# A change to a kernel

A Trainium2 kernel in raw Bass. Each change is traced through the code before it is run; then its result is given, and at the end why.

## The inputs

From the reference program:

~~~python
D_MODEL = 1024
BATCH = 1
SEQ = 256
DEPTH = 2
EPS = 1e-6
ROPE_THETA = 10000.0
D_FF = 2816
GDN_HEADS = 4
GDN_DK = 128
GDN_DV = 128
GDN_CONV = 4
GDN_CHUNK = 64
RET_HEADS = 4
RET_DK = 64
RET_DV = 128
RET_CHUNK = 64
DIL_HEADS = 4
DIL_DH = 128
DIL_PATTERNS = ((128, 1), (512, 4), (2048, 16))
DIFF_HEADS = 4
DIFF_DK = 64
DIFF_DV = 128
Q_BLOCK = 128
GDN_QK_W = GDN_HEADS * GDN_DK
GDN_V_W = GDN_HEADS * GDN_DV
GDN_CONV_W = 2 * GDN_QK_W + GDN_V_W
RET_QK_W = RET_HEADS * RET_DK
RET_V_W = RET_HEADS * RET_DV
IN0_SPLITS = (GDN_CONV_W, GDN_V_W, GDN_HEADS, GDN_HEADS, RET_QK_W, RET_QK_W, RET_V_W, RET_V_W)
IN0_W = sum(IN0_SPLITS)
MIX0_W = GDN_V_W + RET_V_W
DIL_W = DIL_HEADS * DIL_DH
DIFF_QK_W = DIFF_HEADS * 2 * DIFF_DK
DIFF_V_W = DIFF_HEADS * DIFF_DV
IN1_SPLITS = (DIL_W, DIL_W, DIL_W, DIFF_QK_W, DIFF_QK_W, DIFF_V_W)
IN1_W = sum(IN1_SPLITS)
MIX1_W = DIL_W + DIFF_V_W
N_EVEN = (DEPTH + 1) // 2
N_ODD = DEPTH // 2
MIX_WIDTH = 1024
A_GROUPS = 4
CHUNK = 128
def setup_inputs(seed=0):
    out = dict(first_inputs(seed))
    for name, value in second_inputs(seed + 1).items():
        if name != "x":
            out[name + "_2"] = value
    return out
def setup_inputs(seed=0):
    import zlib
    import numpy as np
    out = dict(_drawn_inputs(seed))
    spreads = {}
    factors = {'l1_lambda_k1': 8.271,
     'l1_lambda_k2': 7.46,
     'sgu_ln_b_2': 3.824,
     'rwkv_w2_2': 3.825,
     'nsa_cmp_pos_k_2': 8.0,
     'moe_router_b_2': 4.307,
     'l0_ffn2_norm': 2.779,
     'l1_ffn2_norm': 2.936,
     'rwkv_k_k_2': 2.763,
     'rwkv_gn_b_2': 3.156,
     'nsa_cmp_pos_v_2': 2.91,
     'l1_ffn1_norm': 4.294,
     'l1_mix_norm': 3.362,
     'l1_diff_norm': 3.317}
    for name, (base, spread) in spreads.items():
        noise = np.random.default_rng([zlib.crc32(name.encode()), seed]).standard_normal(out[name].shape)
        drawn = base * np.exp(spread * noise) if base else spread * noise
        out[name] = jnp.asarray(drawn.astype(out[name].dtype))
    for name, factor in factors.items():
        out[name] = (out[name] * factor).astype(out[name].dtype)
    return out
~~~

## The kernel

This version passes the check below. Parts that the changes do not touch are left out, as marked.

~~~python
import math
from contextlib import ExitStack
import numpy as np
import concourse.bass as bass
from concourse import mybir
F32 = mybir.dt.float32
F32R = mybir.dt.float32r
BF16 = mybir.dt.bfloat16
ACT = mybir.ActivationFunctionType
ALU = mybir.AluOpType
AX = mybir.AxisListType
P = 128
SEQ, D_MODEL, D_FF = 256, 1024, 2816
TT = SEQ // P
KT = D_MODEL // P
EXPERTS, D_EXPERT = 8, 1408
EPS = 1e-6
STEP = 3 * D_MODEL
COLS = STEP // KT
# ... lines 20 to 26 left out
NETWORK = [("ffn", 0), ("delta", 1), ("ffn", 2), ("ffn", 3), ("attention", 4), ("ffn", 5), ("final", 0),
           ("rwkv", 6), ("ffn", 7), ("sparse", 8), ("moe", 9), ("final", 1)]
FF_STEPS, EXPERT_STEPS = D_FF // P, D_EXPERT // P
OUT_STEPS = -(-D_MODEL // COLS)
# ... lines 31 to 34 left out
STEPS = {"ffn": FF_STEPS, "moe": EXPERTS * EXPERT_STEPS + 1, "final": 0, "delta": DELTA_T + DELTA_K + OUT_STEPS,
# ... lines 36 to 39 left out
        self.at, self.width = {}, 0
# ... lines 41 to 56 left out
class Progress:
    def __init__(self, marks, sem, name):
        self.marks, self.sem, self.name, self.n = marks, sem, name, 0
    def __call__(self, label=None):
# ... lines 61 to 66 left out
class Stage:
    def __init__(self, marks, sems, name):
        self.tensor, self.vector, self.scalar, self.pool = (
            sems.setdefault(f"{name}_{e}", Progress(marks, None, f"{name}_{e}"))
            for e in ("tensor", "vector", "scalar", "pool"))
STAGES = ("norm", "ffn", "delta", "attention", "rwkv", "sparse", "moe", "proj", "inverse")
def network_kernel(nc, x_in, stream, columns_in, rows_in, tables_in, gains_in, out, marks):
    ctx = ExitStack()
    with ctx:
        def sb(name, shape):
            return ctx.enter_context(nc.sbuf_tensor(name, shape, F32))
        def sem(name):
            return ctx.enter_context(nc.semaphore(name))
        ring = sb("ring", [P, SLOTS, STEP])
        X = sb("X", [P, TT, D_MODEL])
        hT_hi, hT_lo = (ctx.enter_context(nc.sbuf_tensor(n, [P, KT, SEQ], F32R)) for n in ("hT_hi", "hT_lo"))
        O = sb("O", [P, TT, D_MODEL])
# ... lines 84 to 87 left out
        rms = sb("rms", [P, TT])
        rstd = sb("rstd", [P, TT])
        rstd_f = sb("rstd_f", [P, TT])
        rstd_diag = O[:, 0, 0:TT * P].rearrange("p (t c) -> p t c", t=TT)
        rstd_row = sb("rstd_row", [P, SEQ])
        warm = sb("warm", [P, 1])
        psum = ctx.enter_context(nc.psum_tensor("psum", [P, 8, 512], F32))
        class Arena:
            def __enter__(self):
                self.own, self.taken = ExitStack(), 0
                return self
            def __exit__(self, *error):
                self.own.close()
            def __call__(self, name, shape, dtype=F32):
                self.taken += 4 * math.prod(shape[1:])
                return self.own.enter_context(nc.sbuf_tensor(name, shape, dtype))
            def beyond_split(self, name):
                left = 4 * 4 * STEP - self.taken
                if left > 0:
                    self(name, [P, left // 4])
        with Arena() as take:
            w_hi, w_lo = (take(n, [P, 2, STEP], F32R) for n in ("w_hi", "w_lo"))
            silu, gated = (take(n, [P, 2, SEQ]) for n in ("silu", "gated"))
            act_hi, act_lo = (take(n, [P, 2, SEQ], F32R) for n in ("act_hi", "act_lo"))
            gain_row = take("gain_row", [P, D_MODEL])
            fT_hi, fT_lo = (take(n, [P, KT, SEQ], F32R) for n in ("fT_hi", "fT_lo"))
        def col(name):
            return columns[:, COLUMN[name]]
        def row(name):
            return rows[:, ROW[name]]
        def table(name):
            return tables[:, TABLE[name]]
        def wide(ap, n):
            return ap.unsqueeze(len(ap.shape)).to_broadcast(list(ap.shape) + [n])
        def over(ap, n):
            return ap.unsqueeze(1).to_broadcast([ap.shape[0], n, ap.shape[1]])
        ident, ones = table("ident"), table("ones")
        eps, ln_eps, gn_eps, two_eps = (table("eps")[:, i:i + 1] for i in range(4))
# ... lines 126 to 128 left out
        hi_last_ready = sem("hi_last_ready")
        lo_ready = sem("lo_ready")
        lo_last_ready = sem("lo_last_ready")
# ... lines 132 to 135 left out
        ffn_silu_ready = sem("ffn_silu_ready")
        ffn_gated = sem("ffn_gated")
        row_loaded = sem("gain_row_loaded")
        ffn_act_ready = sem("ffn_act_ready")
        stored = sem("out_stored")
        progress = {}
# ... lines 142 to 144 left out
        for name, one in progress.items():
            one.sem = sem(name)
        first_loaded, loaded = progress["first_loaded"].sem, progress["loaded"].sem
        norm, ffn, delta, attn = (stages[n] for n in ("norm", "ffn", "delta", "attention"))
        rwkv, sparse, moe, proj, inverse = (stages[n] for n in ("rwkv", "sparse", "moe", "proj", "inverse"))
        def after(label):
            name, n = marks.get(label, ("norm_tensor", 1))
            return progress[name].sem, n
        bank_of, bank_order = {}, []
        def open_bank(pe, label):
            n = len(bank_order)
            bank_of[label] = n % 8
            bank_order.append(label)
            if n >= 8 and bank_order[n - 8] is not None:
                pe.wait_ge(*after(f"used {bank_order[n - 8]}"))
            return psum[:, n % 8, :]
# ... lines 161 to 169 left out
        def bank(label):
            return psum[:, bank_of[label], :]
        first_step, total = [], 0
        for kind, _ in NETWORK:
            first_step.append(total)
            total += STEPS[kind]
        moe_first = total - sum(STEPS[kind] for kind, _ in NETWORK if kind == "moe")
# ... lines 177 to 180 left out
        def split_hi(act, g, gv, parts=range(3), freed=None):
# ... lines 182 to 191 left out
        def split_lo(dve, g, gv, parts=range(2)):
            k = in_ring(g, g)[0]
            for i in parts:
                dve.wait_ge(hi_ready, 2 * gv + i + 1)
                dve.tensor_tensor(part(w_lo, g, i), ring[:, k, i * PART:(i + 1) * PART], part(w_hi, g, i).bitcast(F32), ALU.subtract) \
                   .then_inc(lo_ready, 1)
        def split_lo_last(pool, g, gv):
            k = in_ring(g, g)[0]
            pool.wait_ge(hi_last_ready, gv + 1)
            pool.tensor_tensor(part(w_lo, g, 2), ring[:, k, 2 * PART:STEP], part(w_hi, g, 2).bitcast(F32), ALU.subtract) \
                .then_inc(lo_last_ready, 1)
# ... lines 203 to 205 left out
        def three_passes(pe, out_, w, x, first, last):
            pe.matmul(out_, w[0], x[0], start=first, stop=False, skip_group_check=True)
            pe.matmul(out_, w[0], x[1], start=False, stop=False, skip_group_check=True)
            return pe.matmul(out_, w[1], x[0], start=False, stop=last, skip_group_check=True)
        idle_w = ident.bitcast(BF16)[:, 0:P]
        idle_x = ident.bitcast(BF16).unsqueeze(1).to_broadcast([P, 2, 2 * P])
        def keep_warm(pe, bank_, n):
            for _ in range(n):
                pe.matmul(bank_.rearrange("p (o c) -> p o c", o=2), idle_w, idle_x, start=True, stop=True, skip_group_check=True)
# ... lines 215 to 228 left out
        def gain_of(n):
            return columns[:, KT * NETWORK[n][1]:KT * (NETWORK[n][1] + 1)]
# ... lines 231 to 245 left out
        def norm_turned_scalar(act, n):
            for t, q in places(KT, range(TT)):
                act.wait_ge(*after(f"norm {n} turn {t} {q}"))
                src = bank(f"norm {n} turn {t} {q}")
                for k in range(4):
                    act.activation(hT_hi[normed(t, q, k)], src[:, k * P:(k + 1) * P], ACT.Copy, scale=gain_of(n)[:, q + k:q + k + 1]) \
                       .then_inc(*norm.scalar(f"norm {n} hi {t} {q}"))
        def norm_tensor(pe, n):
            turn_tensor(pe, f"norm {n}", norm, KT, [f"norm {n} xn {t}" for t in range(TT)], warm=(4, 0))
# ... lines 255 to 314 left out
        def turn_tensor(pe, name, stage, tiles, sources, ts=range(TT), warm=(0, 0)):
# ... lines 316 to 328 left out
        def turn_vector(dve, name, stage, tiles, ts=range(TT)):
# ... lines 330 to 335 left out
        def turn_scalar(act, name, stage, tiles, ts=range(TT)):
# ... lines 337 to 339 left out
        def wait_hT(eng, name, t=TT - 1, k=KT - 1):
            eng.wait_ge(*after(f"{name} hT {t} {k - k % 4}"))
# ... lines 342 to 355 left out
        def proj_tensor(pe, name, g0, kinds, source, tiles=KT, between={}, after_first=None, warm=0, after_tile={}, keep_last=False):
# ... lines 357 to 391 left out
        def proj_copies_scalar(act, name, at, kinds, place, between={}, ahead=False):
            g0 = first_step[at]
            act.wait_ge(*after(f"norm {at} rstd"))
            for n, (s, kind, j) in enumerate(proj_tiles(kinds)):
# ... lines 396 to 399 left out
                if owner(n, kind) == 0:
                    act.wait_ge(*after(f"{name} {s} {j}"))
                    (dst, src), = place(s, j, bank(f"{name} {s} {j}"))
                    act.activation(dst, src, ACT.Copy, scale=rstd[:, j:j + 1]).then_inc(*proj.scalar(f"used {name} {s} {j}"))
        def proj_copies_vector(dve, name, at, kinds, place, between={}, ahead=False):
# ... lines 405 to 429 left out
        def wait_proj(eng, name, kinds, steps=range(99)):
            tiles = [(owner(n, kind), s, j) for n, (s, kind, j) in enumerate(proj_tiles(kinds)) if s in steps]
            for mine in range(2):
                for _, s, j in [x for x in tiles if x[0] == mine][-1:]:
                    eng.wait_ge(*after(f"used {name} {s} {j}"))
        def out_tensor(pe, name, at, tiles=KT, after_first=None, warm=0):
            g0, into_ffn = first_step[at] + STEPS[NETWORK[at][0]] - OUT_STEPS, NETWORK[at + 1][0] == "ffn"
# ... lines 437 to 454 stand in the diff
                head_scalar(act, at + 1, (0,))
                split_hi(act, g0 + OUT_STEPS, g0 + OUT_STEPS, freed=f"{name} out {OUT_STEPS - 2} {TT - 1}")
                head_scalar(act, at + 1, (1, 2))
# ... lines 458 to 467 stand in the diff
                c0, c1 = s * COLS, min((s + 1) * COLS, D_MODEL)
                dve.wait_ge(*after(f"{name} out {s} {j}"))
                dve.tensor_tensor(X[:, j, c0:c1], X[:, j, c0:c1], bank(f"{name} out {s} {j}")[:, 0:c1 - c0], ALU.add) \
                   .then_inc(*proj.vector(f"used {name} out {s} {j}"))
# ... lines 472 to 477 stand in the diff
                    head_vector(dve, at + 1, (1, 2))
            if into_ffn:
# ... lines 480 to 482 left out
        def out_turn_vector(dve, name, at, stage, tiles=KT, meanwhile=None):
# ... lines 484 to 495 left out
        for kind, _ in NETWORK:
# ... lines 497 to 613 left out
        def load_gain_row(act, which):
            act.dma_start(gain_row[:, :], gains_in[which].partition_broadcast(P)).then_inc(row_loaded, 16)
        def gained(dve, at, to):
            dve.wait_ge(row_loaded, 16 * sum(kind in ("final", "moe") for kind, _ in NETWORK[:at + 1]))
            for t in range(TT):
                yield dve.scalar_tensor_tensor(to[:, t, :], X[:, t, :], rstd[:, t:t + 1], gain_row[:, :], ALU.mult, ALU.mult)
        def final_vector(dve, at):
            for t in range(TT):
                rstd_vector(dve, at, t)
            for t, ins in enumerate(gained(dve, at, X)):
                ins.then_inc(*norm.vector(f"x {at + 1} {t}"))
                for k in range(KT):
                    marks[f"x {at + 1} {t} {k}"] = marks[f"x {at + 1} {t}"]
# ... lines 627 to 662 left out
        def inverse_tensor(pe, name, T, U, Y, AM, warm=0):
# ... lines 664 to 836 left out
            def does(label, *args, **kw):
                act.activation(*args, **kw).then_inc(*delta.scalar(label))
# ... lines 839 to 888 left out
            def root(t, label):
                mine = slice(8 * t, 8 * t + 8)
                act.wait_ge(*after(label))
                act.wait_ge(*after(f"used delta ro {t}"))
                does(f"delta o square {t}", d_out_square[:, t, :], O[:, t, :], ACT.Square)
                act.wait_ge(*after(f"delta o sum {t}"))
                does(f"delta o root {t}", d_rms[:, mine], d_sum[:, mine], ACT.Sqrt, scale=1.0 / P, bias=eps)
# ... lines 896 to 902 left out
            def does(label, op, *args, wait=None):
                op(*args).then_inc(*delta.vector(label))
            def settle():
                dve.wait_ge(*delta.vector.so_far())
# ... lines 907 to 1033 left out
        def softmax_tail_vector(dve, stage, name, S, small, count=None):
# ... lines 1035 to 1050 left out
        def turn_unit_tensor(pe, stage, label, s, source, warm=0):
# ... lines 1052 to 1111 left out
            def does(label, *args, **kw):
                act.activation(*args, **kw).then_inc(*attn.scalar(label))
# ... lines 1114 to 1139 left out
            def does(label, op, *args):
                op(*args).then_inc(*attn.vector(label))
            def settle():
                dve.wait_ge(*attn.vector.so_far())
# ... lines 1144 to 1333 left out
            def does(label, *args, **kw):
                act.activation(*args, **kw).then_inc(*sparse.scalar(label))
# ... lines 1336 to 1379 left out
            def does(label, op, *args):
                op(*args).then_inc(*sparse.vector(label))
            def settle():
                dve.wait_ge(*sparse.vector.so_far())
# ... lines 1384 to 1499 left out
        def matrices(ap, first=0):
# ... lines 1501 to 1628 left out
            def does(label, *args, **kw):
                act.activation(*args, **kw).then_inc(*rwkv.scalar(label))
# ... lines 1631 to 1675 left out
            def root(t):
                act.wait_ge(*after(f"rwkv y var {t}"))
                does(f"rwkv y root {t}", r_stat[:, 4, 8 * t:8 * t + 8], r_stat[:, 3, 8 * t:8 * t + 8], ACT.Sqrt, scale=1.0 / 64, bias=gn_eps)
# ... lines 1679 to 1694 left out
            def does(label, op, *args):
                op(*args).then_inc(*rwkv.vector(label))
            def settle():
                dve.wait_ge(*rwkv.vector.so_far())
# ... lines 1699 to 1842 left out
        UP_BANK, AUX_BANK, DOWN_LAG = 4, 6, 2
        CHUNKS = [(t, h) for t in range(TT) for h in range(2)]
        with Arena() as take:
            take.beyond_split("m_filler")
            take("m_kept", [P, 8 * SEQ + D_MODEL])
            hn_hi, hn_lo = (take(n, [P, TT, D_MODEL], F32R) for n in ("hn_hi", "hn_lo"))
# ... lines 1849 to 1863 stand in the diff
        even_taken = sem("moe_even_taken")
        odd_taken = sem("moe_odd_taken")
# ... lines 1866 to 1887 left out
        def unit(m):
            e, s = divmod(m, EXPERT_STEPS)
            first = m - s % 2
# ... lines 1891 to 1893 left out
        def up_products(u, n, tiles, o):
            banks = psum[:, UP_BANK:UP_BANK + 2, :] if tiles == 2 else psum[:, UP_BANK + u % 2:UP_BANK + u % 2 + 1, :]
            return banks[:, :, o * n * P:(o + 1) * n * P]
        def by_tile(x, u, n, tiles):
            return x[:, :, 0:n * P] if tiles == 2 else x[:, u % 2:u % 2 + 1, 0:n * P]
        def turned_unit(u, fs, tiles):
            slots = tiles * P
            b = up_bank(u, 0, tiles).rearrange("p (f c) -> p f c", f=2)
# ... lines 1902 to 1933 stand in the diff
            def piece(x, p, first=False):
                if p == 0:
                    pe.wait_ge(pick_ready, 3 * x + 3)
                if p >= 2 or not first:
                    pe.wait_ge(odd_taken if p % 2 else even_taken, half * x + p // 2)
                b, what = psum[:, AUX_BANK + p % 2, :], pieces(tiles)[p]
                if what == "back":
                    for j in range(tiles):
                        for t in range(TT):
                            ins = pe.transpose(b[:, (j * TT + t) * P:(j * TT + t + 1) * P], m_pick[:, t, j * P:(j + 1) * P].bitcast(F32), ident)
# ... lines 1944 to 1950 stand in the diff
                    for k in range(512 // slots):
# ... lines 1952 to 1955 left out
                ins.then_inc(piece_ready, 1)
# ... lines 1957 to 1967 left out
            def up(m, after_quarter=None):
# ... lines 1969 to 1972 left out
                if s == 0:
                    pe.wait_ge(even_taken, half * e + half)
                    pe.wait_ge(odd_taken, half * e + half)
# ... lines 1976 to 1987 left out
            def turn(m):
                u, fs = unit(m)
                pe.wait_ge(ffn_gated, 2 * (f0 + u) + 1)
# ... lines 1991 to 1995 left out
            def down(f, g, part_):
# ... lines 1997 to 2000 left out
                for j in range(tiles):
                    for h in range(2):
                        c = slice(part_ * PART + h * 512, part_ * PART + (h + 1) * 512)
# ... lines 2004 to 2009 stand in the diff
                fs = unit(m)[1]
                up(m, (lambda: turn(m - 1)) if tiles == 1 and m == fs[0] and m > 0 else None)
                if m < DOWN_LAG:
                    pe.nop().then_inc(steps_used, 1)
                else:
                    pe.wait_ge(lo_last_ready, moe_first + m + 1)
                    down(m - DOWN_LAG, moe_first + m, 2)
                pe.wait_ge(ffn_up_ready, f0 + m + 1)
                pe.nop().then_inc(early_used, 1)
# ... lines 2019 to 2029 left out
            if tiles == 1:
                turn(MOE_STEPS - 1)
            down(MOE_STEPS - 1, total - 1, 1)
# ... lines 2033 to 2049 stand in the diff
            def piece(x, parity, p):
                act.wait_ge(piece_ready, n_pieces * x + p + 1)
# ... lines 2052 to 2060 left out
            def round_act(m):
                u, fs = unit(m)
                act.wait_ge(turned_ready, u + 1)
                act.wait_ge(steps_used, moe_first + m + 1)
                act.activation(act_of(act_hi, fs, tiles), turned_unit(u, fs, tiles), ACT.Copy).then_inc(ffn_gated, 1)
            def result(e, parity):
                act.wait_ge(steps_used, moe_first + EXPERT_STEPS * (e + 1) + DOWN_LAG)
# ... lines 2068 to 2083 stand in the diff
                    if what == "result":
                        result(x, x % 2)
# ... lines 2086 to 2096 left out
        def moe_vector(dve, at):
            def does(label, op, *args):
# ... lines 2099 to 2119 stand in the diff
                does(None, dve.tensor_tensor, m_above[:, t, :, :], over(l, EXPERTS), wide(l, EXPERTS), ALU.is_gt)
                does(None, dve.tensor_tensor, m_equal[:, t, :, :], over(l, EXPERTS), wide(l, EXPERTS), ALU.is_equal)
# ... lines 2122 to 2133 left out
            dve.wait_ge(*after("moe exp"))
# ... lines 2135 to 2139 left out
            settle()
            does(None, dve.tensor_tensor, m_route[:, 0:EXPERTS, 1, :].rearrange("p e t -> p t e"), m_logits[:, :, :],
# ... lines 2142 to 2147 stand in the diff
                 m_rank[:, :, :], ALU.add, ALU.mult)
            does("used moe before", dve.tensor_reduce, m_most[:, :], b[:, TT * EXPERTS:(TT + 1) * EXPERTS], AX.X, ALU.max)
            settle()
# ... lines 2151 to 2175 stand in the diff
                ins.then_inc(odd_taken, 1)
            def result(e, parity):
                for j in range(tiles):
# ... lines 2179 to 2185 stand in the diff
                dve.wait_ge(ffn_gated, 2 * (f0 + u) + 2)
                dve.tensor_tensor(act_of(act_lo, fs, tiles), turned_unit(u, fs, tiles), act_of(act_hi, fs, tiles).bitcast(F32), ALU.subtract) \
                   .then_inc(ffn_act_ready, 1)
            def chunk(e, c):
                t, h = CHUNKS[c]
# ... lines 2191 to 2206 stand in the diff
                    if what == "result":
                        result(x, x % 2)
                        rounded(m)
                if g + 2 < total:
                    split_lo(dve, g + 2, g + 2, (0,))
                if tiles == 1 and m == fs[-1] and not result_in(m, tiles):
# ... lines 2213 to 2219 stand in the diff
                        piece(x, x % 2, p)
                if tiles == 2 and m == fs[-1] and not result_in(m, tiles):
# ... lines 2222 to 2227 left out
            dve.wait_ge(chunk_added, len(CHUNKS) * EXPERTS)
# ... lines 2229 to 2240 left out
        def _(pe):
            pe.wait_ge(first_loaded, 16 * FIRST_LOADS)
            for at, (kind, n) in enumerate(NETWORK):
# ... lines 2244 to 2248 left out
                    head_tensor(pe, at)
                elif NETWORK[at - 1][0] == "final":
# ... lines 2251 to 2258 stand in the diff
                else:
                    MIXERS[kind]["tensor"](pe, at)
        @block.scalar
        def _(act):
            act.wait_ge(first_loaded, 16 * FIRST_LOADS)
# ... lines 2264 to 2280 stand in the diff
                elif kind != "final":
                    MIXERS[kind]["scalar"](act, at)
        @block.vector
        def _(dve):
            dve.wait_ge(first_loaded, 16 * FIRST_LOADS)
            for at, (kind, n) in enumerate(NETWORK):
# ... lines 2287 to 2293 stand in the diff
                    if at == 0:
                        split_lo(dve, 0, 0)
# ... lines 2296 to 2302 stand in the diff
                if kind == "ffn":
# ... lines 2304 to 2307 left out
        def _(pool):
# ... lines 2309 to 2317 left out
        def _(sp):
            sp.dma_start(X[:, :, :], x_in.rearrange("o (t p) d -> p (o t) d", p=P)).then_inc(first_loaded, 16)
# ... lines 2320 to 2322 left out
            def load_early(g, gv, before):
                k = in_ring(g, g)[0]
                if before is not None:
                    sp.wait_ge(lo_ready, 2 * (before + 1))
                sp.dma_start(ring[:, k, 0:2 * PART], stream[gv, :, 0:2 * PART]).then_inc(early_loaded[k], 16)
            def load_late(g, gv, before):
                k = in_ring(g, g)[0]
                if before is not None:
                    sp.wait_ge(lo_last_ready, before + 1)
# ... lines 2332 to 2350 left out
            for t in range(TT):
                sp.wait_ge(*after(f"x {len(NETWORK)} {t}"))
                sp.dma_start(out.rearrange("o (t p) d -> p (o t) d", p=P)[:, t, :], X[:, t, :]).then_inc(stored, 16)
# ... lines 2354 to 2364 left out
def expert_steps(gate, up, down):
    steps = np.zeros((EXPERTS * EXPERT_STEPS + 1, P, STEP), np.float32)
    for e in range(EXPERTS):
        for s in range(0, EXPERT_STEPS, 2):
            c = slice(s * P, min(s + 2, EXPERT_STEPS) * P)
            both = np.concatenate([by_row_tile(gate[e][:, c]), by_row_tile(up[e][:, c])], axis=2)
# ... lines 2371 to 2380 left out
    at = 0
# ... lines 2382 to 2388 left out
    for kind, n in NETWORK:
# ... lines 2390 to 2437 left out
    c[:, COLUMN["router"]] = by_row_tile(a["moe_router_2"][0]).reshape(P, -1)
# ... lines 2439 to 2471 left out
    for half, theta, dim in ((32, 10000.0, 64), (64, 10000.0, 128), (8, 500000.0, 16)):
# ... lines 2473 to 2496 left out
    marks = {}
    for _ in range(2):
# ... lines 2499 to 2504 left out
~~~

## The check

Each version is built for the chip and then run in the instruction-level simulator with its race detector on. The run must end, and the outputs must be finite and agree with the reference within bounds. A version can fail by a data race, a semaphore race, a deadlock, NaN or inf, wrong values, a read of memory that it has not written, or a refusal by the build. The simulator fills memory that was never written with NaN and refuses most reads of bytes that still belong to an earlier tile. The race detector takes semaphore waits and drains, with what follows from them, as order. Queue order serves between TensorE's matmuls and transposes, except in the row-tile case below; on another engine it does not order a compute instruction's write after an earlier compute instruction's read, whatever the distance. It also counts as data races, when nothing orders them, two engines on one PSUM bank and 32-partition quadrant, reads included; two matmuls from different row tiles of one tiling mode into one bank and quadrant; and two Pool instructions in which different Q7 cores both read or both write the same 16 partitions, the cores being counted from each operand's start partition. A wait on an engine's compute instruction covers its earlier compute instructions. Most reads of SBUF or PSUM bytes last written under another tensor's name are refused, padding included.

## Change 1, to the kernel above

~~~diff
--- before.py
+++ after.py
@@ -437,18 +437,25 @@
             if into_ffn:
                 skip_banks(0 if after_first is None else 6)
             heads = {(1, 0): lambda: head_tensor(pe, at + 1, (0,)), (2, 0): lambda: head_tensor(pe, at + 1, (1, 2))}
+            routes = {(1, 0): lambda: route_turn_tensor(pe, at + 1, 0), (1, 1): lambda: router_tensor(pe, range(0, 2), True),
+                      (2, 0): lambda: [route_turn_tensor(pe, at + 1, p) for p in (1, 2)]}
             proj_tensor(pe, f"{name} out", g0, "k" * OUT_STEPS, name, tiles, after_first=after_first, warm=warm,
-                        after_tile=heads if into_ffn else {}, keep_last=into_ffn)
+                        after_tile=heads if into_ffn else routes, keep_last=into_ffn)
         def out_scalar(act, at, name, done, stage, tiles=KT, meanwhile=None):
             g0 = first_step[at] + STEPS[NETWORK[at][0]] - OUT_STEPS
             if meanwhile is None:
                 turn_scalar(act, name, stage, tiles, range(TT - 1))
             act.wait_ge(*after(done))
+            if NETWORK[at + 1][0] == "moe":
+                load_gain_row(act, 2)
             split_hi(act, g0, g0)
             if meanwhile is not None:
                 turn_scalar(act, name, stage, tiles, range(TT - 1))
                 meanwhile()
             turn_scalar(act, name, stage, tiles, range(TT - 1, TT))
+            if NETWORK[at + 1][0] == "moe":
+                route_scalar(act, at + 1)
+                return
             for g in range(g0 + 1, g0 + OUT_STEPS):
                 split_hi(act, g, g)
             if NETWORK[at + 1][0] == "ffn":
@@ -458,10 +465,16 @@
                 split_hi(act, g0 + OUT_STEPS + 1, g0 + OUT_STEPS + 1, (0, 1), freed=f"{name} out {OUT_STEPS - 1} {TT - 1}")
         def out_pool(pool, at):
             g0 = first_step[at] + STEPS[NETWORK[at][0]] - OUT_STEPS
-            for g in range(g0, min(g0 + OUT_STEPS + 1, moe_first)):
+            if NETWORK[at + 1][0] == "moe":
+                route_pool(pool, at + 1)
+                return
+            for g in range(g0, g0 + OUT_STEPS + 1):
                 split_lo_last(pool, g, g)
         def out_vector(dve, name, at):
             g0, into_ffn = first_step[at] + STEPS[NETWORK[at][0]] - OUT_STEPS, NETWORK[at + 1][0] == "ffn"
+            into_moe = NETWORK[at + 1][0] == "moe"
+            if into_moe:
+                router_vector(dve, at + 1)
             for s, kind, j in proj_tiles("k" * OUT_STEPS):
                 if j == 0 and g0 + s + 1 < moe_first:
                     split_lo(dve, g0 + s + 1, g0 + s + 1)
@@ -472,6 +485,11 @@
                 for k in range(KT):
                     if c0 < (k + 1) * P <= c1:
                         marks[f"x {at + 1} {j} {k}"] = marks[f"used {name} out {s} {j}"]
+                if into_moe and (s, j) == (2, 0):
+                    dve.wait_ge(*after(f"moe square 1 {TT - 1}"))
+                    dve.scalar_tensor_tensor(m_partial[:, :], m_squares[:, 0, :], eps, m_squares[:, 1, :], ALU.add, ALU.add) \
+                       .then_inc(*moe.vector("moe partial"))
+                    split_lo(dve, moe_first, moe_first, (0,))
                 if into_ffn and (s, j) == (1, 1):
                     head_vector(dve, at + 1, (0,))
                 elif into_ffn and (s, j) == (2, 0):
@@ -1849,15 +1867,111 @@
             y_hi, y_lo = (take(n, [P, TT, D_MODEL], F32R) for n in ("y_hi", "y_lo"))
             m_pick = take("m_pick", [P, TT, SEQ], F32R)
             m_back = take("m_back", [P, 2, TT, SEQ], F32R)
-            m_now = take("m_now", [P, 2, TT])
-            m_gate = take("m_gate", [P, 2, TT])
+            m_now = take("m_now", [P, 3, TT])
+            m_gate = take("m_gate", [P, 2, TT, 2])
             m_route = take("m_route", [P, EXPERTS + 1, 2, TT])
             m_logits, m_rank = (take(n, [P, TT, EXPERTS]) for n in ("m_logits", "m_rank"))
             m_above, m_equal = (take(n, [P, TT, EXPERTS, EXPERTS]) for n in ("m_above", "m_equal"))
             m_one = take("m_one", [P, 2, TT])
             m_most = take("m_most", [P, 1])
             m_most_int = take("m_most_int", [P, 1], mybir.dt.int32)
-            m_router_hi, m_router_lo = (take(n, [P, KT, EXPERTS], F32R) for n in ("m_router_hi", "m_router_lo"))
+            m_router = take("m_router", [P, KT, EXPERTS])
+            m_squares = take("m_squares", [P, OUT_STEPS, TT])
+            m_partial = take("m_partial", [P, TT])
+        with Arena() as take:
+            take.beyond_split("x_filler")
+            take("x_kept", [P, 8 * SEQ + D_MODEL])
+            take("x_rows", [P, 2 * TT * D_MODEL])
+            m_xT = take("m_xT", [P, KT, SEQ])
+            m_squared = take("m_squared", [P, TT, D_MODEL])
+        def out_piece(s):
+            return slice(s * COLS, min((s + 1) * COLS, D_MODEL))
+        def route_turn_tensor(pe, n, p, ts=range(TT)):
+            label = f"moe turn {p}"
+            b = bank(label) if label in bank_of and ts[0] > 0 else open_bank(pe, label)
+            for t in ts:
+                for i in range(2):
+                    k = 2 * p + i
+                    pe.wait_ge(*after(f"x {n} {t} {k}"))
+                    ins = pe.transpose(b[:, (i * TT + t) * P:(i * TT + t + 1) * P], X[:, t, k * P:(k + 1) * P], ident)
+                ins.then_inc(*moe.tensor(f"moe turn {p} {t}"))
+        def router_tensor(pe, ks, first=False):
+            b = open_bank(pe, "moe logits") if first else bank("moe logits")
+            for k in ks:
+                for t in range(TT):
+                    pe.wait_ge(*after(f"moe xT {k // 2} {t}"))
+                    ins = pe.matmul(b[:, EXPERTS * t:EXPERTS * (t + 1)], m_xT[:, k, t * P:(t + 1) * P], m_router[:, k, :],
+                                    start=k == 0 and t == 0, stop=k == KT - 1, skip_group_check=True)
+                    if k == KT - 1:
+                        ins.then_inc(*moe.tensor(f"moe logits {t}"))
+        def route_copy_scalar(act, p, ts=range(TT)):
+            act.wait_ge(*after(f"moe turn {p} {ts[-1]}"))
+            src = bank(f"moe turn {p}").rearrange("p (i c) -> p i c", i=2)
+            c = slice(ts[0] * P, (ts[-1] + 1) * P)
+            act.activation(m_xT[:, 2 * p:2 * p + 2, c], src[:, :, c], ACT.Copy).then_inc(*moe.scalar(f"used moe turn {p}"))
+            for t in ts:
+                marks[f"moe xT {p} {t}"] = marks[f"used moe turn {p}"]
+        def route_scalar(act, n):
+            g0 = moe_first - OUT_STEPS
+            def square(s, t):
+                c = out_piece(s)
+                act.wait_ge(*after(f"x {n} {t} {c.stop // P - 1}"))
+                act.activation(m_squared[:, t, c], X[:, t, c], ACT.Square, scale=D_MODEL ** -0.5,
+                               accum_out=m_squares[:, s, t:t + 1]).then_inc(*moe.scalar(f"moe square {s} {t}"))
+            def rounded(s, t):
+                act.wait_ge(*after(f"moe xg {s} {t}"))
+                act.activation(hn_hi[:, t, out_piece(s)], O[:, t, out_piece(s)], ACT.Copy).then_inc(*moe.scalar(f"moe hn hi {s} {t}"))
+            def root(t):
+                act.wait_ge(*after(f"moe square 2 {t}"))
+                act.wait_ge(*after("moe partial"))
+                act.activation(rms[:, t:t + 1], m_squares[:, 2, t:t + 1], ACT.Sqrt, bias=m_partial[:, t:t + 1]) \
+                   .then_inc(*moe.scalar(f"moe root {t}"))
+            act.activation(warm[:, :], eps, ACT.Sqrt)
+            split_hi(act, g0 + 1, g0 + 1)
+            for t in range(TT):
+                square(0, t)
+                rounded(0, t)
+            split_hi(act, g0 + 2, g0 + 2)
+            route_copy_scalar(act, 0)
+            for t in range(TT):
+                square(1, t)
+                rounded(1, t)
+            split_hi(act, moe_first, moe_first, (0,))
+            route_copy_scalar(act, 1)
+            split_hi(act, moe_first, moe_first, (1,))
+            route_copy_scalar(act, 2)
+            square(2, 0)
+            root(0)
+            rounded(2, 0)
+            route_copy_scalar(act, 3, (0,))
+            square(2, 1)
+            root(1)
+            rounded(2, 1)
+        def route_pool(pool, n):
+            g0 = moe_first - OUT_STEPS
+            def scaled(s, t):
+                c = out_piece(s)
+                pool.wait_ge(*after(f"x {n} {t} {c.stop // P - 1}"))
+                pool.tensor_tensor(O[:, t, c], X[:, t, c], gain_row[:, c], ALU.mult).then_inc(*moe.pool(f"moe xg {s} {t}"))
+            def less_rounded(s, t):
+                c = out_piece(s)
+                pool.wait_ge(*after(f"moe hn hi {s} {t}"))
+                pool.tensor_tensor(hn_lo[:, t, c], O[:, t, c], hn_hi[:, t, c].bitcast(F32), ALU.subtract).then_inc(*moe.pool(f"moe hn {s} {t}"))
+            split_lo_last(pool, g0, g0)
+            split_lo_last(pool, g0 + 1, g0 + 1)
+            pool.wait_ge(row_loaded, 16 * sum(kind in ("final", "moe") for kind, _ in NETWORK[:n + 1]))
+            for t in range(TT):
+                scaled(0, t)
+            split_lo_last(pool, g0 + 2, g0 + 2)
+            for t in range(TT):
+                less_rounded(0, t)
+            for s in (1, 2):
+                for t in range(TT):
+                    scaled(s, t)
+                    less_rounded(s, t)
+        def router_vector(dve, n):
+            dve.tensor_tensor(m_router[:, :, :], col("router").rearrange("p (k e) -> p k e", k=KT), wide(gain_of(n), EXPERTS), ALU.mult) \
+               .then_inc(*moe.vector("moe router"))
         turned_ready = sem("moe_turned_ready")
         pick_ready = sem("moe_pick_ready")
         piece_ready = sem("moe_piece_ready")
@@ -1902,32 +2016,33 @@
             return b[:, :, 0:slots] if len(fs) == 2 else b[:, fs[0] % 2:fs[0] % 2 + 1, 0:slots]
         def act_of(x, fs, tiles):
             return x[:, :, 0:tiles * P] if len(fs) == 2 else x[:, fs[0] % 2:fs[0] % 2 + 1, 0:tiles * P]
-        def by_load(eng, at, run):
+        def by_load(eng, at, run, final):
             eng.wait_ge(*after("moe most"))
             most = eng.value_load(m_most_int[0:1, 0:1], min_val=0, max_val=SEQ)
-            with eng.If(most > 1):
+            before = {name: one.n for name, one in progress.items()}
+            with eng.If(most < P + 1):
+                run(eng, at, 1)
+                final(eng, at + 1)
+            for name, n in before.items():
+                progress[name].n = n
+            with eng.Else():
                 run(eng, at, 2)
-            with eng.Else():
-                run(eng, at, 1)
+                final(eng, at + 1)
         def moe_tensor(pe, at):
-            b = open_bank(pe, "moe logits")
-            keep_warm(pe, b, 12)
-            pe.wait_ge(*after("moe router"))
-            for t in range(TT):
-                for k in range(KT):
-                    ins = three_passes(pe, b[:, EXPERTS * t:EXPERTS * (t + 1)], [x[:, k, t * P:(t + 1) * P] for x in (hT_hi, hT_lo)],
-                                       [x[:, k, :] for x in (m_router_hi, m_router_lo)], k == 0, k == KT - 1)
-            ins.then_inc(*moe.tensor("moe logits"))
+            route_turn_tensor(pe, at, 3, (0,))
+            router_tensor(pe, (2, 3))
+            route_turn_tensor(pe, at, 3, (1,))
+            router_tensor(pe, (4, 5, 6, 7))
             b = open_bank(pe, "moe before")
-            keep_warm(pe, b, 7)
+            keep_warm(pe, b, 9)
             pe.wait_ge(*after("moe chosen"))
-            for c, (w0, w1) in enumerate((("upper", None), ("ones", "upper"), ("ones", "ones"))):
-                o = b[:, c * EXPERTS:(c + 1) * EXPERTS]
-                ins = pe.matmul(o, table(w0), m_rank[:, 0, :], start=True, stop=w1 is None, skip_group_check=True)
-                if w1:
-                    ins = pe.matmul(o, table(w1), m_rank[:, 1, :], start=False, stop=True, skip_group_check=True)
-            ins.then_inc(*moe.tensor("moe before"))
-            by_load(pe, at, experts_tensor)
+            both, first = m_rank.rearrange("p t e -> p (t e)"), over(m_rank[:, 0, :], 2)
+            pe.matmul(b[:, 0:2 * EXPERTS], table("upper"), both, start=True, stop=False, skip_group_check=True)
+            pe.matmul(b[:, EXPERTS:3 * EXPERTS].rearrange("p (o e) -> p o e", o=2), ones, first, start=False, stop=False, skip_group_check=True)
+            pe.matmul(b[:, 2 * EXPERTS:3 * EXPERTS], ones, m_rank[:, 1, :], start=False, stop=True, skip_group_check=True) \
+              .then_inc(*moe.tensor("moe before"))
+            keep_warm(pe, bank("moe turn 3"), 6)
+            by_load(pe, at, experts_tensor, lambda pe, n: None)
         def experts_tensor(pe, at, tiles):
             slots, n_pieces, half = tiles * P, len(pieces(tiles)), len(pieces(tiles)) // 2
             f0 = ffn_steps_before[at]
@@ -1944,7 +2059,7 @@
                 elif what == "gate":
                     for j in range(tiles):
                         for t in range(TT):
-                            ins = pe.matmul(b[:, j:j + 1], m_pick[:, t, j * P:(j + 1) * P].bitcast(F32), m_now[:, 1, t:t + 1],
+                            ins = pe.matmul(b[:, 2 * j:2 * j + 2], m_pick[:, t, j * P:(j + 1) * P].bitcast(F32), m_now[:, 1:3, t],
                                             start=t == 0, stop=t == TT - 1, skip_group_check=True)
                 else:
                     source = (hn_hi, hn_lo)[what[0]]
@@ -2004,6 +2119,9 @@
                         ins = three_passes(pe, psum[:, 2 * j + h, :], [x[:, f % 2, j * P:(j + 1) * P] for x in (act_hi, act_lo)],
                                            [x[:, g % 2, c] for x in (w_hi, w_lo)], s == 0, s == EXPERT_STEPS - 1)
                 ins.then_inc(steps_used, 1)
+            for s in range(OUT_STEPS):
+                for t in range(TT):
+                    pe.wait_ge(*after(f"moe hn {s} {t}"))
             for p in range(n_pieces):
                 piece(0, p, True)
             for m in range(MOE_STEPS):
@@ -2033,17 +2151,18 @@
             for c in range(len(CHUNKS)):
                 chunk(EXPERTS - 1, (EXPERTS - 1) % 2, c)
         def moe_scalar(act, at):
-            act.wait_ge(*after("moe normed"))
-            act.activation(hn_hi[:, :, :], O[:, :, :], ACT.Copy).then_inc(*moe.scalar("moe normed hi"))
-            split_hi(act, moe_first, moe_first, (0, 1))
-            split_hi(act, moe_first + 1, moe_first + 1, (0, 1))
             for g in range(moe_first, moe_first + DOWN_LAG):
                 k, n = in_ring(g, g)
                 act.wait_ge(late_loaded[k], 16 * n)
             act.nop().then_inc(hi_last_ready, DOWN_LAG)
+            act.activation(warm[:, :], eps, ACT.Exp)
             act.wait_ge(*after("moe less max"))
             act.activation(m_logits[:, :, :], m_logits[:, :, :], ACT.Exp).then_inc(*moe.scalar("moe exp"))
-            by_load(act, at, experts_scalar)
+            act.activation(warm[:, :], eps, ACT.Silu)
+            def final(act, n):
+                load_gain_row(act, NETWORK[n][1])
+                norm_scalar(act, n)
+            by_load(act, at, experts_scalar, final)
         def experts_scalar(act, at, tiles):
             slots, n_pieces, half = tiles * P, len(pieces(tiles)), len(pieces(tiles)) // 2
             f0 = ffn_steps_before[at]
@@ -2068,16 +2187,21 @@
                 act.wait_ge(odd_taken, half * e + 1)
                 for j in range(tiles):
                     for h in range(2):
-                        act.activation(y_hi[:, j, h * 512:(h + 1) * 512], psum[:, 2 * j + h, :], ACT.Copy, scale=m_gate[:, parity, j:j + 1]) \
+                        act.activation(y_hi[:, j, h * 512:(h + 1) * 512], psum[:, 2 * j + h, :], ACT.Copy, scale=m_gate[:, parity, j, 0:1]) \
                            .then_inc(y_hi_ready, 1)
             for p in range(0, n_pieces, 2):
                 piece(0, 0, p)
+            split_hi(act, moe_first + 1, moe_first + 1, (0, 1))
             for m in range(MOE_STEPS):
                 (u, fs), g = unit(m), moe_first + m
                 if m == fs[-1]:
                     act.wait_ge(ffn_up_ready, f0 + m + 1)
                     act.wait_ge(ffn_act_ready, f0 + u - (0 if tiles == 2 else 1))
-                    act.activation(by_tile(silu, u, len(fs), tiles), up_products(u, len(fs), tiles, 0), ACT.Silu).then_inc(ffn_silu_ready, 1)
+                    act.wait_ge(odd_taken, half * (m // EXPERT_STEPS) + 1)
+                    for j in range(tiles):
+                        ins = act.activation(by_tile(silu, u, len(fs), tiles)[:, j, :], up_products(u, len(fs), tiles, 0)[:, j, :], ACT.Silu,
+                                             scale=m_gate[:, m // EXPERT_STEPS % 2, j, 1:2])
+                    ins.then_inc(ffn_silu_ready, 1)
                 if g + 2 < total:
                     split_hi(act, g + 2, g + 2, (0,))
                 for x, what, p in jobs(m, tiles):
@@ -2099,21 +2223,17 @@
                 op(*args).then_inc(*moe.vector(label))
             def settle():
                 dve.wait_ge(*moe.vector.so_far())
-            router = col("router").rearrange("p (k e) -> p k e", k=KT)
-            does(None, dve.tensor_copy, m_router_hi[:, :, :], router)
-            settle()
-            does("moe router", dve.tensor_tensor, m_router_lo[:, :, :], router, m_router_hi[:, :, :].bitcast(F32), ALU.subtract)
-            for ins in gained(dve, at, O):
-                ins.then_inc(*moe.vector("moe normed"))
-            dve.wait_ge(*after("moe normed hi"))
-            does(None, dve.tensor_tensor, hn_lo[:, :, :], O[:, :, :], hn_hi[:, :, :].bitcast(F32), ALU.subtract)
-            for g in range(moe_first, moe_first + 2):
-                split_lo(dve, g, g)
-            dve.wait_ge(hi_last_ready, moe_first + DOWN_LAG)
-            dve.nop().then_inc(lo_last_ready, DOWN_LAG)
-            dve.wait_ge(*after("moe logits"))
-            does("used moe logits", dve.tensor_tensor, m_logits[:, :, :], bank("moe logits")[:, 0:TT * EXPERTS].rearrange("p (t e) -> p t e", t=TT),
-                 over(row("router_b"), TT), ALU.add)
+            dve.wait_ge(*after("moe turn 3 1"))
+            does("moe xT 3 1", dve.tensor_copy, m_xT[:, 6:8, P:2 * P], bank("moe turn 3").rearrange("p (i c) -> p i c", i=2)[:, :, P:2 * P])
+            split_lo(dve, moe_first, moe_first, (1,))
+            for t in range(TT):
+                dve.wait_ge(*after(f"moe root {t}"))
+            does(None, dve.reciprocal, rstd[:, :], rms[:, :])
+            settle()
+            for t in range(TT):
+                dve.wait_ge(*after(f"moe logits {t}"))
+                does("used moe logits", dve.scalar_tensor_tensor, m_logits[:, t, :], bank("moe logits")[:, EXPERTS * t:EXPERTS * (t + 1)],
+                     rstd[:, t:t + 1], row("router_b"), ALU.mult, ALU.add)
             settle()
             for t in range(TT):
                 l = m_logits[:, t, :]
@@ -2142,6 +2262,10 @@
                  wide(m_one[:, 1, :], EXPERTS), ALU.mult)
             does(None, dve.memset, m_route[:, EXPERTS, 0, :], -1.0)
             does(None, dve.memset, m_route[:, EXPERTS, 1, :], 0.0)
+            does("moe now", dve.tensor_copy, m_now[:, 2, :], rstd[:, :])
+            dve.wait_ge(lo_last_ready, moe_first)
+            dve.wait_ge(hi_last_ready, moe_first + DOWN_LAG)
+            dve.nop().then_inc(lo_last_ready, DOWN_LAG)
             dve.wait_ge(*after("moe before"))
             b = bank("moe before")
             does(None, dve.scalar_tensor_tensor, m_rank[:, :, :], b[:, 0:TT * EXPERTS].rearrange("p (t e) -> p t e", t=TT), 1.0,
@@ -2151,25 +2275,26 @@
             does(None, dve.tensor_scalar, m_route[:, 0:EXPERTS, 0, :].rearrange("p e t -> p t e"), m_rank[:, :, :], -1.0, None, ALU.add)
             does("moe most", dve.tensor_copy, m_most_int[:, :], m_most[:, :])
             settle()
-            by_load(dve, at, experts_vector)
-            for t in range(TT):
-                dve.nop().then_inc(*ffn.vector(f"x {at + 1} {t}"))
+            pick(dve, 0, SEQ)
+            def final(dve, n):
+                for t in range(TT):
+                    dve.nop().then_inc(*ffn.vector(f"x {n} {t}"))
+                final_vector(dve, n)
+            by_load(dve, at, experts_vector, final)
+        def pick(dve, x, slots):
+            dve.tensor_copy(m_now[:, 0:2, :], m_route[:, x, :, :]).then_inc(pick_ready, 1)
+            dve.wait_ge(pick_ready, 3 * x + 1)
+            for t in range(TT):
+                dve.tensor_scalar(m_pick[:, t, 0:slots], table("slots")[:, 0:slots], m_now[:, 0, t:t + 1], None, ALU.is_equal) \
+                   .then_inc(pick_ready, 1)
         def experts_vector(dve, at, tiles):
             slots, n_pieces = tiles * P, len(pieces(tiles))
             f0 = ffn_steps_before[at]
-            def pick(x, first=False):
-                if not first:
-                    dve.wait_ge(piece_ready, n_pieces * x)
-                dve.tensor_copy(m_now[:, :, :], m_route[:, x, :, :]).then_inc(pick_ready, 1)
-                dve.wait_ge(pick_ready, 3 * x + 1)
-                for t in range(TT):
-                    dve.tensor_scalar(m_pick[:, t, 0:slots], table("slots")[:, 0:slots], m_now[:, 0, t:t + 1], None, ALU.is_equal) \
-                       .then_inc(pick_ready, 1)
             def piece(x, parity, p):
                 dve.wait_ge(piece_ready, n_pieces * x + p + 1)
                 b, what = psum[:, AUX_BANK + 1, :], pieces(tiles)[p]
                 if what == "gate":
-                    ins = dve.tensor_copy(m_gate[:, parity, 0:tiles], b[:, 0:tiles])
+                    ins = dve.tensor_copy(m_gate[:, parity, 0:tiles, :], b[:, 0:2 * tiles].rearrange("p (j o) -> p j o", o=2))
                 else:
                     n = 512 // slots
                     ins = dve.tensor_copy(gathered(hT_lo, tiles, parity, slice(what[1], what[1] + n)), b.rearrange("p (k s) -> p k s", k=n))
@@ -2179,7 +2304,7 @@
                     for h in range(2):
                         dve.wait_ge(y_hi_ready, 2 * tiles * e + 2 * j + h + 1)
                         c = slice(h * 512, (h + 1) * 512)
-                        dve.scalar_tensor_tensor(y_lo[:, j, c], psum[:, 2 * j + h, :], m_gate[:, parity, j:j + 1], y_hi[:, j, c].bitcast(F32),
+                        dve.scalar_tensor_tensor(y_lo[:, j, c], psum[:, 2 * j + h, :], m_gate[:, parity, j, 0:1], y_hi[:, j, c].bitcast(F32),
                                                  ALU.mult, ALU.subtract).then_inc(y_ready, 1)
             def rounded(m):
                 u, fs = unit(m)
@@ -2191,16 +2316,18 @@
                 dve.wait_ge(chunk_ready, len(CHUNKS) * e + c + 1)
                 x = X[:, t, h * 512:(h + 1) * 512]
                 dve.tensor_tensor(x, x, psum[:, AUX_BANK + c % 2, :], ALU.add).then_inc(chunk_added, 1)
-            dve.wait_ge(lo_last_ready, moe_first + DOWN_LAG)
-            pick(0, True)
             for p in range(1, n_pieces, 2):
                 piece(0, 0, p)
+            split_lo(dve, moe_first + 1, moe_first + 1)
             for m in range(MOE_STEPS):
                 (u, fs), g = unit(m), moe_first + m
                 if m == fs[-1]:
                     dve.wait_ge(ffn_silu_ready, f0 + u + 1)
-                    dve.tensor_tensor(by_tile(gated, u, len(fs), tiles), by_tile(silu, u, len(fs), tiles), up_products(u, len(fs), tiles, 1),
-                                      ALU.mult).then_inc(ffn_gated, 1)
+                    for j in range(tiles):
+                        ins = dve.scalar_tensor_tensor(by_tile(gated, u, len(fs), tiles)[:, j, :], up_products(u, len(fs), tiles, 1)[:, j, :],
+                                                       m_gate[:, m // EXPERT_STEPS % 2, j, 1:2], by_tile(silu, u, len(fs), tiles)[:, j, :],
+                                                       ALU.mult, ALU.mult)
+                    ins.then_inc(ffn_gated, 1)
                 if moe_first + DOWN_LAG <= g + 1 < total - 1:
                     split_lo_last(dve, g + 1, g + 1)
                 for x, what, p in jobs(m, tiles):
@@ -2213,7 +2340,8 @@
                     rounded(m)
                 for x, what, p in jobs(m, tiles):
                     if what == "pick":
-                        pick(x)
+                        dve.wait_ge(piece_ready, n_pieces * x)
+                        pick(dve, x, slots)
                     elif what == "chunk":
                         chunk(x, p)
                     elif what == "piece" and p % 2:
@@ -2251,8 +2379,6 @@
                     keep_warm(pe, psum[:, 7, :], 16)
                     head_tensor(pe, at)
                 if kind == "moe":
-                    norm_tensor(pe, at)
-                    wait_hT(pe, f"norm {at}")
                     moe_tensor(pe, at)
                 elif kind == "ffn":
                     ffn_tensor(pe, at)
@@ -2264,17 +2390,17 @@
             for at, (kind, n) in enumerate(NETWORK):
                 if at == first_mixer:
                     act.wait_ge(loaded, 16 * LOADS)
-                if kind in ("final", "moe"):
-                    load_gain_row(act, n if kind == "final" else 2)
-                    norm_scalar(act, at)
-                else:
+                if kind == "final":
+                    if NETWORK[at - 1][0] != "moe":
+                        load_gain_row(act, n)
+                        norm_scalar(act, at)
+                elif kind != "moe":
                     head_scalar(act, at, (3,) if after_mixer(at) else PAIRS)
                     if at == 0:
                         split_hi(act, 0, 0)
                         split_hi(act, 1, 1, (0, 1))
                     stats_scalar(act, at)
                 if kind == "moe":
-                    norm_turned_scalar(act, at)
                     moe_scalar(act, at)
                 elif kind == "ffn":
                     ffn_scalar(act, at)
@@ -2287,7 +2413,8 @@
                 if at == first_mixer:
                     dve.wait_ge(loaded, 16 * LOADS)
                 if kind == "final":
-                    final_vector(dve, at)
+                    if NETWORK[at - 1][0] != "moe":
+                        final_vector(dve, at)
                     continue
                 if kind != "moe":
                     head_vector(dve, at, (3,) if after_mixer(at) else PAIRS)
@@ -2296,7 +2423,6 @@
                     if kind == "ffn" and not after_mixer(at):
                         split_lo(dve, first_step[at] + 1, first_step[at] + 1)
                 else:
-                    norm_vector(dve, at)
                     moe_vector(dve, at)
                 if kind == "moe":
                     continue
~~~

### Trace

1. The hunks, in order.
- `out_tensor`: `routes` puts X transposes and `router_tensor(pe, range(0, 2), True)` between out-projection tiles.
- `out_scalar`, `out_pool`, `out_vector`: early `load_gain_row(act, 2)`, `route_scalar`, `route_pool`, `router_vector`, `m_partial`, `split_lo` of `moe_first` part 0.
- Arenas: `m_now` [P,3,TT], `m_gate` [P,2,TT,2], new `m_router`, `m_squares`, `m_partial`; a new arena holds `m_xT` and `m_squared`.
- New route functions: banks "moe turn 0..3" and "moe logits"; `hn_hi`, `hn_lo`, `O`, `rms`.
- `by_load`: `If(most < P + 1)`, `final` inside both branches, progress counts rewound.
- `moe_tensor`: turn 3 per token tile, three "moe before" matmuls, `keep_warm` into "moe turn 3".
- Experts: gate matmul two columns wide, waits on "moe hn", rstd applied at Silu and the gated product.
- `moe_vector`: copy from "moe turn 3", `rstd`, `m_now[:, 2, :]`, `pick` hoisted.
- Engine loops: the moe norm removed, final skipped after moe.

2. Numbers. TT=2, KT=8, COLS=384, OUT_STEPS=3; `out_piece` gives 0:384, 384:768, 768:1024. The marks `c0 < (k + 1) * P <= c1` give k=0..2, 3..5, 6..7. `c.stop // P - 1` is 2, 5, 7, the last mark of each piece. Turn p reads k=2p, 2p+1: turn 0 after out (1,0) needs s=0; turns 1 and 2 after (2,0) need k≤5, which is s≤1; turn 3 needs s=2. Every transpose follows the matmuls it depends on.

3. Space. The new arena takes 49152 (filler) + 12288 + 16384 + 8192 + 8192 bytes, the offsets of filler, `m_kept`, `hn_hi`/`hn_lo`, `y_hi`, `y_lo`. So `m_xT` lies on `y_hi` and `m_squared` on `y_lo`, and the total does not grow. The three new small tiles add a few hundred bytes.

4. Aliases. Are `y_hi`/`y_lo` written while `m_xT`/`m_squared` are live? `result` runs after `by_load`, whose "moe most" follows "moe logits" and "moe root". Both are written under their own names before they are read. `load_gain_row` follows `act.wait_ge(*after(done))`; what `done` covers and the sparse arena layout are left out.

5. `m_router`. `router_vector` writes it and marks "moe router"; the old `pe.wait_ge(*after("moe router"))` is gone. Is the read in `router_tensor` ordered? The PE has waited on "x n t k" in `route_turn_tensor`, marks of later DVE adds, and a wait on an engine's compute instruction covers its earlier compute instructions. Closed by that wait.

6. "moe logits" accumulation. `start=k == 0 and t == 0` clears the bank's bits; t=1, k=0 finds columns 8:16 clear and overwrites; later k add. The Trainium skill, "PSUM — Partial Sum Buffer", names this idiom for disjoint columns. Bank order from the diff: out(1,0), turn 0, out(1,1), logits, out(2,0), turn 1, turn 2, out(2,1), turn 3, before. By `open_bank` the logits bank comes round again only eight openings later, so no `start=True` of the openings that follow it in this list lands in it. The DVE reads columns 0:8 after "moe logits 0" (k=7, t=0), while the k=7, t=1 matmul writes columns 8:16 of that bank. The DVE wait for t=0 does not cover the t=1 matmul. That is a second suspicion, kept for step 10.

7. Bank "moe turn 3", three engines. The PE runs `route_turn_tensor(pe, at, 3, (0,))`, then `router_tensor(pe, (2, 3))`, then `route_turn_tensor(pe, at, 3, (1,))` into the same bank: `bank(label) if label in bank_of and ts[0] > 0`.
- t=0 writes columns 0:128 and 256:384 and marks "moe turn 3 0".
- ACT runs `route_copy_scalar(act, 3, (0,))`: it waits "moe turn 3 0" and reads `src[:, :, 0:128]` on all 128 partitions.
- t=1 writes columns 128:256 and 384:512. Its waits are "x n 1 6" and "x n 1 7", the DVE add of out (2,1). The preceding router call waits "moe xT 1 t", the ACT copy of turn 1, which is earlier than the copy of turn 3.

Does the DVE add (2,1) follow the ACT copy? Its printed waits are the out tile, and before it "moe square 1 1" and `hi_ready` for `moe_first` part 0. Both ACT instructions stand ahead of `route_copy_scalar(act, 1)`. So the t=1 transposes do not follow the ACT read.

The other direction: before the copy ACT waits "moe turn 3 0", "x n 0 7", "moe partial" and "moe xg 2 0". Pool's `scaled(2, 0)` waits only on "x n 0 7" and earlier ACT roundings. `split_hi(act, moe_first, moe_first, (1,))` has hidden waits (lines 182 to 191 are left out), but it precedes the copy of turn 2, which the PE needs only after the t=1 transposes; a wait there on those transposes has no printed label. The copy and the transposes share a bank and all four quadrants with no order either way. The same PSUM page states that disjoint columns in one bank and quadrant still collide.

8. The DVE read of that bank. `does("moe xT 3 1", dve.tensor_copy, ...)` waits "moe turn 3 1", so it follows the PE. Against the ACT read there is nothing: "moe turn 3 1" does not follow the ACT copy (step 7), and the "moe root" waits come after this copy in the DVE queue. The check counts read against read on one bank, so this pair is unordered too. The later `keep_warm(pe, bank("moe turn 3"), 6)` is safe, since k=6 waited both "moe xT 3 0" and "moe xT 3 1".

9. "moe before". Matmul 1 (start) writes 0:16 with upper·rank0, upper·rank1. Matmul 2 adds ones·rank0 on 8:16 and overwrites 16:24, whose bits are clear. Matmul 3 adds ones·rank1 on 16:24. This equals the three old groups.

10. Back to step 6. Before its t=0 read the DVE waited "moe root 0/1", which are ACT marks with no dependence on the logits, and `settle()`, its own queue. The t=1 matmul at k=7 stays unordered against the t=0 read of "moe logits". It is a second bank conflict, later than step 7.

11. Remaining places.
- `O` is overwritten by Pool after "x n t k", which follows out matmuls that follow the turn of `O`.
- `hn_hi` and `hn_lo` are read after the new "moe hn s t" waits.
- `lo_last_ready`: Pool covers g0..g0+2, reaching `moe_first`; the DVE waits that value, then adds `DOWN_LAG`. The count is unchanged.
- `m_now[:, 2, :]` precedes pick 0, and the PE waits `pick_ready` 3.
- `rms`² = eps + three partial means of squares, with scale 1024^-0.5 squared; rstd enters through the gathered gate column.
- `first_mm` in the gate piece for j=1 clears bits only after j=0 is finished.
- Branch counts are rewound, so both branches use equal label values.

12. Weighing. No printed line gives the build a reason to refuse, and no wait cycle was found. The unordered ACT read and PE write on "moe turn 3" (step 7) is met first, before the ACT/DVE pair (step 8) and the logits bank (step 10). None has a closing wait among the printed lines, and the detector judges by waits and not by timing. The forecast is a data race on a PSUM bank.

Verdict before the run: it fails with a data race (chance of passing: 10 in 100).

### Result

The version failed with a data race.

~~~text
PsumBankConflict: PSUM bank conflict (core 0): Activation READ(psum) and the earlier PE WRITE(psum) both use PSUM bank 1, partitions 0-31, and nothing orders them: the earlier instruction is PE instruction #10841 and engine Activation is only synchronized with PE instructions through #10835.
Prior Instruction I-9050 :  PE Matmult wait:S[proj_vector]>=90 out=[dt.float32@psum_set+896:[[4096, 128], [1, 128]]] in=[dt.float32@tables_set+4:[[5166, 128], [1, 128]], dt.float32@X_set+1920:[[2048, 128], [1, 128]]] start_tensor_calc=True stop_tensor_calc=True is_transpose=True tile_size=(128, 128) tile_position=(0, 0)  update:S[moe_tensor]++1
Current Instruction I-18481 : ACT Activation wait:S[moe_tensor]>=7 out=[dt.float32@m_xT_set+1536:[[2048, 128], [256, 2], [1, 128]]] in=[dt.float32@psum_set+512:[[4096, 128], [256, 2], [1, 128]], 0, 1, 0] func=ActivationFunctionType.Copy  update:S[moe_scalar]++1
~~~

## Trying a fix

Step 7 found it. `S[moe_tensor]>=7` is "moe turn 3 0"; psum offset 896 is t=1, i=1, in bank 1. A PE wait on "moe xT 3 0" before those transposes also orders step 8's DVE read. Step 10's `moe logits` read needs the last token tile's mark.

~~~diff
--- before.py
+++ after.py
@@ -2032,4 +2032,5 @@
             route_turn_tensor(pe, at, 3, (0,))
             router_tensor(pe, (2, 3))
+            pe.wait_ge(*after("moe xT 3 0"))
             route_turn_tensor(pe, at, 3, (1,))
             router_tensor(pe, (4, 5, 6, 7))
@@ -2232,5 +2233,5 @@
             settle()
             for t in range(TT):
-                dve.wait_ge(*after(f"moe logits {t}"))
+                dve.wait_ge(*after(f"moe logits {TT - 1}"))
                 does("used moe logits", dve.scalar_tensor_tensor, m_logits[:, t, :], bank("moe logits")[:, EXPERTS * t:EXPERTS * (t + 1)],
                      rstd[:, t:t + 1], row("router_b"), ALU.mult, ALU.add)
~~~

The t=1 transposes now follow the ACT copy, and the DVE copy follows those transposes, so all three users of bank 1 are in a chain. Both logits reads follow the final matmul. The ACT copy needs only "moe turn 3 0" and work of output tile (2,0) or earlier, so no printed wait cycle arises. Counts and space stay unchanged. A fault later in the experts, or in left-out lines, is the main risk. Chance of passing: 77 in 100.

The patched version failed with a data race.

~~~text
RaceCondition: Single-core race (core 0)
WRITE(warm) without proper synchronization with prior op WRITE(warm) which is Activation instruction #990, but this WRITE is only synchronized with Activation instructions through #988.
Prior Instruction I-18493 : ACT Activation out=[dt.float32@warm_set:[[1, 128], [1, 1]]] in=[dt.float32@tables_set:[[5166, 128], [1, 1]], 0, 1, 0] func=ActivationFunctionType.Exp 
Current Instruction I-18496 : ACT Activation out=[dt.float32@warm_set:[[1, 128], [1, 1]]] in=[dt.float32@tables_set:[[5166, 128], [1, 1]], 0, 1, 0] func=ActivationFunctionType.Silu 
~~~

### A second try, on top of the first

The first fault is gone: neither PSUM bank is named, and the run has passed on to `moe_scalar`. A fault it hid now shows. Both instructions are on ACT and write `warm`: the earlier one, #990, is `act.activation(warm[:, :], eps, ACT.Exp)`, the current one is the `ACT.Silu` line. The current one is ordered only after ACT #988. Between them stand the wait on "moe less max", whose DVE work does not follow #990, and the exponential of `m_logits`, whose mark "moe exp" ACT never waits on. Queue order does not serve on ACT. The change added both writes. A repair needs ACT to wait on a completion at or after #990. "moe exp" is the first mark after that write, so waiting on it needs no new count. The `ACT.Sqrt` write to `warm` in `route_scalar` drew no report and is left alone.

~~~diff
--- before.py
+++ after.py
@@ -2160,4 +2160,5 @@
             act.wait_ge(*after("moe less max"))
             act.activation(m_logits[:, :, :], m_logits[:, :, :], ACT.Exp).then_inc(*moe.scalar("moe exp"))
+            act.wait_ge(*after("moe exp"))
             act.activation(warm[:, :], eps, ACT.Silu)
             def final(act, n):
~~~

A wait on "moe exp" covers ACT's earlier compute instructions, #990 among them, so the two writes of `warm` become ordered. The mark belongs to an instruction already ahead in ACT's own queue, so no cycle can arise, and no count or space total moves. The experts and the final norm inside the branches have not yet been shown to run clean, and left-out lines such as `norm_scalar` may hold another unordered access. That remains the risk. Chance of passing: 75 in 100.

The patched version passed the check.

The passing run bears out both reported causes, and the patch removes both faults (not run on a chip). The sentence "A repair needs ACT to wait on a completion at or after #990" is too strict: a separate dummy tile for the `ACT.Silu` line would also part the two writes. "The ACT copy needs only" rested on left-out waits of `split_hi`. No run tested the logits hunk alone, nor showed that step 8's pair needed ordering. The patch gives up the overlap of the t=1 transposes with the ACT copy, which also stands behind Pool's "moe xg 2 0", and of the first logits read with the last matmul.

## Why change 1 failed

One rule decides the first fault: two engines on one PSUM bank and quadrant need a wait between them, even for disjoint columns. The check states it, and the Trainium skill, "PSUM — Partial Sum Buffer", agrees: such a pair collides, with status 1004 and wrong reads. A chip could meet this collision whenever the two accesses overlap in time (not run).

The second rule is the check's: on ACT, queue order alone does not order two writes of the same bytes. No printed line reads `warm`, so no wrong output follows from that pair in the printed code. As far as the printed lines show, the last hunk, the wait on "moe exp", therefore only quiets the check, while the PE wait of the first patch removes a collision that a chip could meet.

Before the change, "moe logits" was marked once, after all its matmuls. The split turn 3 and both `warm` lines of `moe_scalar` did not exist.

The trace in hindsight. Step 7 decided it and named the reported pair with the right columns. One phrase there is false: `scaled(2, 0)` "waits only on "x n 0 7" and earlier ACT roundings"; the Pool queue also waits on `row_loaded`, `hi_last_ready` and the k=2 and k=5 marks. The message settles that neither these nor the left-out waits of `split_hi` order the pair. The patched version lacks the faults of steps 8 and 10, through the PE wait and `after(f"moe logits {TT - 1}")`; neither was run alone. The trace missed the two writes of `warm` in `moe_scalar`, a second fault that the first one hid. Steps 2 and 6 (placement of `after_tile`), 4 and 11 (`O`) rested on left-out lines. Step 3 missed that `m_router` replaces `m_router_hi` and `m_router_lo`: 512 bytes per partition go, while the three new tiles take 288 and the larger `m_now` and `m_gate` 24, so the small tiles shrink by 200 bytes before padding and do not add a few hundred; nothing in the verdict hung on it.

To carry over. When a PSUM tile is filled and drained piece by piece, check for each reader whether a later matmul or transpose, or another engine's read, uses the same bank and quadrant without a wait between them; disjoint columns do not separate them. Give each piece its own bank, or let waits, directly or through a chain, order every two accesses that different engines make to one bank and quadrant, reads included. Check scratch tiles too: under this check, a second ACT write of one dummy tile must come after a wait that covers the first, or after an explicit drain of ACT between the two.
